# A change to a kernel

A Trainium2 kernel in raw Bass. Each change is traced through the code before it is run; then its result is given, and at the end why.

## The inputs

From the reference program:

~~~python
D_MODEL = 1024
BATCH = 1
SEQ = 256
DEPTH = 2
N_MIXERS = 2
N_META = 16
GRID_W = 64
NA_KH = 8
NA_KW = 16
NA_HEADS = 16
NA_HEAD_DIM = D_MODEL // NA_HEADS
DA_HEADS = 8
DA_HEAD_DIM = D_MODEL // (2 * DA_HEADS)
T5_BUCKETS = 32
T5_MAX_DIST = 128
Q_BLOCK = 128
D_FF = int(math.ceil(8 * D_MODEL / 3 / 128)) * 128
FFN_RES = 0.5
RMS_EPS = 1e-6
N_A_LAYERS = (DEPTH + 1) // 2
N_B_LAYERS = DEPTH // 2
DEPTH_2 = 1
CHUNK = 64
RW_HEADS = 8
RW_HEAD_DIM = 64
RW_WIDTH = RW_HEADS * RW_HEAD_DIM
RW_DECAY_LORA = 64
RW_AAA_LORA = 64
RW_GATE_LORA = 128
RW_GN_EPS = 64e-5
ML_HEADS = 4
ML_HEAD_DIM = 128
ML_WIDTH = ML_HEADS * ML_HEAD_DIM
ML_CONV = 4
ML_NORM_EPS = 1e-5
N_BRANCH = 2
PEER_HEADS = 8
PEER_KEYS = 128
PEER_EXPERTS = PEER_KEYS * PEER_KEYS
PEER_QDIM = 256
PEER_HALF = PEER_QDIM // 2
PEER_TOPK = 16
PEER_TOKEN_BLOCK = 128
RW_COLS = 3 * RW_WIDTH + RW_DECAY_LORA + RW_AAA_LORA + RW_GATE_LORA
ML_COLS = 4 * ML_WIDTH + 2 * ML_HEADS
GATE_COLS = N_BRANCH * D_MODEL
def setup_inputs(seed=0):
    out = dict(first_inputs(seed))
    for name, value in second_inputs(seed + 1).items():
        if name != "x":
            out[name + "_2"] = value
    return out
def setup_inputs(seed=0):
    import zlib
    import numpy as np
    out = dict(_drawn_inputs(seed))
    spreads = {}
    factors = {'da_subln_g': 4.03,
     'norm1_g_2': 6.213,
     'rw_a0_2': 6.694,
     'rw_k_k_2': 36.72,
     'rw_k_a_2': 5.085,
     'rw_gn_w_2': 64.0,
     'rw_gn_b_2': 64.0,
     'ml_conv_q_b_2': 200.0,
     'ml_conv_k_b_2': 200.0,
     'ml_b_i_2': 64.0,
     'ml_norm_w_2': 64.0,
     'gate_b_2': 8.0,
     'norm2_g_2': 50.24,
     'final_g_2': 21.571,
     'rw_w0_2': 4.647,
     'rw_w_up_2': 8.0,
     'ml_conv_q_w_2': 8.0,
     'ml_conv_k_w_2': 8.0,
     'ml_b_f_2': 21.501,
     'peer_w_q_2': 3.575,
     'peer_sub_keys_2': 3.46,
     'peer_u_2': 4.238,
     'peer_v_2': 3.545}
    for name, (base, spread) in spreads.items():
        noise = np.random.default_rng([zlib.crc32(name.encode()), seed]).standard_normal(out[name].shape)
        drawn = base * np.exp(spread * noise) if base else spread * noise
        out[name] = __import__('jax').numpy.asarray(drawn.astype(out[name].dtype))
    for name, factor in factors.items():
        out[name] = (out[name] * factor).astype(out[name].dtype)
    return out
~~~

## The kernel

This version passes the check below. Parts that the changes do not touch are left out, as marked.

~~~python
import math
from contextlib import ExitStack
import numpy as np
import concourse.bass as bass
from concourse import mybir
F32 = mybir.dt.float32
F32R = mybir.dt.float32r
U32 = mybir.dt.uint32
ALU = mybir.AluOpType
ACT = mybir.ActivationFunctionType
AX = mybir.AxisListType
P = 128
D = 1024
KD = D // P
SEQ = 256
META = 16
T = SEQ + META
# ... lines 18 to 25 left out
CH = 64
NCH = SEQ // CH
# ... lines 28 to 40 left out
EARLY = 40
# ... lines 42 to 67 left out
        self.base = 0
# ... lines 69 to 117 left out
def program(nc, a, out, dump=None):
    dump = dump or {}
    with ExitStack() as whole:
        def sb_in(ctx, name, shape, dt=F32):
            return ctx.enter_context(nc.sbuf_tensor(name, shape, dt))
        def tally(name):
            return Tally(whole.enter_context(nc.semaphore(name)))
        ps = whole.enter_context(nc.psum_tensor("ps", [P, 8, 512], F32))
# ... lines 126 to 179 left out
        def pe_linear(pe, w, parts, rhs, kt, ntok, nbuf, bank0=0):
            per_item, nparts = w.cols // P, parts[0].shape[1]
            for i, slot, turn in grouped(pe, w.n, SLOTS):
                pe.wait_ge(lo_done.sem, i + (w.first + 1))
                for t in range(per_item):
                    within, k = divmod(slot * per_item + t, kt)
                    m = turn * (SLOTS * per_item // kt) + within
                    bank = bank0 + within % nbuf
# ... lines 188 to 204 left out
KEY_TILES = [(0, 96), (96, 80), (176, 96)]
QUERY_TILES = [(0, 128), (144, 128)]
META_AT = 128
NA_KEYS = [(0, 176), (96, 176)]
UNITS = 16
TERMS = ((0, 0), (0, 1), (1, 0))
META_BATCHES = [(0, 12), (12, 4)]
def first_block(nc, a, env):
    whole, sb_in, ps, h2, cols, W, col, ident, ones = (
        env[x] for x in ("whole", "sb_in", "ps", "h", "cols", "W", "col", "ident", "ones"))
    ring, ring_full, hi_done, lo_done, loaded = (env[x] for x in ("ring", "ring_full", "hi_done", "lo_done", "loaded"))
    V, A = nc.vector, nc.scalar
# ... lines 217 to 237 left out
    v_turned, v_kept = flags("v_turned", "v_kept")
    (q_scaled, scored, softened, exped, summed_up, normed, turned, turn_kept, pv_done, o_hi_done, o_lo_done) = flags(
        "q_scaled", "scored", "softened", "exped", "summed_up", "normed", "turned", "turn_kept", "pv_done",
        "o_hi_done", "o_lo_done")
    bias_in = flags("bias_in_0", "bias_in_1", "bias_in_2")
    meta_in, meta_zero, m_scored, m_shifted, m_exped, m_normed, m_turned, m_kept, m_pv, m_hi, m_lo = flags(
# ... lines 244 to 247 left out
    with ExitStack() as ctx:
        base = nc.sbuf_base
        y, inv_y, w_in_parts = handed_on(nc, base)
        sb_in(ctx, "y_space", [P, KD, T])
        parts = [sb_in(ctx, "w_hi", [P, SLOTS, SLOT_COLS], F32R)]
        sb_in(ctx, "inv_space", [P, T])
        spare = sb_in(ctx, "spare", [P, (W_IN_PARTS_AT - (nc.sbuf_base - base)) // 4])
        x = [sb_in(ctx, f"x_{part}", [P, KD, T], F32R) for part in ("hi", "lo")]
        h = sb_in(ctx, "h_first", [P, KD, 2 * (P + META)])
        assert base + W_IN_PARTS_AT + 2 * N_SPLIT * D * 4 <= nc.sbuf_base
        parts.append(sb_in(ctx, "w_lo", [P, SLOTS, SLOT_COLS], F32R))
        sq = sb_in(ctx, "sq", [P, KD, T])
        std, inv_h = sb_in(ctx, "std", [P, T]), sb_in(ctx, "inv_h", [P, T])
        eps = col("eps", 0)
        region = nc.sbuf_base
        rows = sb_in(ctx, "rows_a", [P, N_ROWS_A])
        qk = sb_in(ctx, "qk", [P, 2 * KD, T])
        v = sb_in(ctx, "v", [96, 3, D])
        bias = sb_in(ctx, "bias", [P, 3, 2, 352])
# ... lines 267 to 275 stand in the diff
        small = sb_in(ctx, "small", [P, 104])
        region_end = nc.sbuf_base
        top, total, inv = small[:, 0:6], small[:, 6:12], small[:, 12:18]
        ratio, lam, sub_g, m_top = small[:, 21:22], small[:, 22:30], small[:, 30:31], small[0:META, 32:44]
# ... lines 280 to 282 left out
        at = region
        hidden, spots = [], {}
        for part in ("hi", "lo"):
            hidden.append(nc.alloc_sbuf_tensor_at(f"hidden_{part}", [P, KF, T], F32R, offset=at))
# ... lines 287 to 307 left out
        def halves(t):
            return t.rearrange("p (b t) -> p b t", t=P + META)[:, :, 0:P]
# ... lines 310 to 321 stand in the diff
        def gathered_by(b):
            return 2 * b
        def ahead_of(b):
            return 2
        def sp_program(sp):
# ... lines 327 to 330 left out
            def bias_of(i, m):
                if m >= 3:
                    sp.wait_ge(softened, UNITS * i + 2 * m - 4)
                elif m == 0:
                    sp.wait_ge(used, first[("na_v", "da_v")[i]])
                nk = (176 * 2, T)[i]
                sp.dma_start(bias[:, m % 3, :, 0:nk], a[("na_bias", "da_bias")[i]][m]).then_inc(bias_in[m % 3], 16)
# ... lines 338 to 361 left out
        def pe_program(pe):
# ... lines 363 to 454 left out
            def attention(i, b):
# ... lines 456 to 477 left out
                def turn_v(side):
                    pe.wait_ge(taken, taken_before[f"{kind}_v"] + (5 if side == 0 else V_ITEMS[i]))
                    for tile, (t0, n) in enumerate(KEY_TILES):
                        bank, at, heads = turned_place(local, side, tile)
                        for m in range(heads):
                            mm = nc.tensor.transpose(ps[0:n, bank, at + P * m:at + P * m + P], v_t[:, 4 * side + m, t0:t0 + n], ident[:, :])
                        mm.then_inc(v_turned, 1)
                base = UNITS * i
                taken_v, taken_qk = taken_before[f"{kind}_v"], taken_before[f"{kind}_qk"]
                def scores(u):
                    m, tile = unit(u)
# ... lines 489 to 503 stand in the diff
                    pe.wait_ge(normed, base + u + 1)
                    if u >= 1:
                        pe.wait_ge(turn_kept, base + u)
                    if local:
                        key0 = NA_KEYS[tile][0]
                        for j in range(2):
                            k0, nk = KEY_TILES[tile + j]
                            for e in range(2):
                                at = 256 * j + P * e
                                mm = nc.tensor.transpose(ps[0:nk, 4, at:at + P], probs[:, u % 3, e, k0 - key0:k0 - key0 + nk], ident[:, :])
                    else:
                        for j, (k0, nk) in enumerate(KEY_TILES):
                            mm = nc.tensor.transpose(ps[0:nk, 4, P * j:P * j + P], probs[:, u % 3, 0, k0:k0 + nk], ident[:, :])
                    mm.then_inc(turned, 1)
                def pv(u):
                    m, tile = unit(u)
                    pe.wait_ge(turn_kept, base + u + 1)
# ... lines 521 to 533 stand in the diff
                            pe.wait_ge(o_taken, u)
                        if m >= 6:
                            pe.wait_ge(v_kept, 12 + m - 5)
                        for j, (_k0, nk) in enumerate(KEY_TILES):
                            mm = nc.tensor.matmul(ps[:, 5, 0:P], probs_t[0:nk, u % 3, P * j:P * j + P], v[0:nk, j, P * m:P * m + P],
                                                  start=(j == 0), stop=(j == 2))
                    mm.then_inc(pv_done, 1)
# ... lines 541 to 551 stand in the diff
                    if batch:
                        pe.wait_ge(m_lo, batch)
                    for hd in range(META_BATCHES[batch][1]):
                        at = META * hd
                        mm = nc.tensor.transpose(ps[0:META, 6, at:at + META], meta_p[:, 0, at:at + META], ident[0:META, 0:META])
                    mm.then_inc(m_turned, 1)
                def meta_pv(batch):
                    h0, nh = META_BATCHES[batch]
                    pe.wait_ge(m_kept, batch + 1)
                    for hd in range(nh):
                        e = hd % 2
                        mm = nc.tensor.matmul(ps[64 * e:64 * e + 64, 6, META * (hd // 2):META * (hd // 2) + META],
# ... lines 564 to 578 stand in the diff
                            if slot == at + 2:
                                meta_pv(batch)
                n0 = qk_items[i]
# ... lines 582 to 591 left out
                side_banks = (0, 1, 7)
                if local:
                    ntok = T
# ... lines 595 to 601 stand in the diff
                    for slot, ks in ((16, (0, 1)), (17, (2, 3)), (18, (4,)), (19, (5,)), (20, (6, 7))):
                        for k in ks:
                            o_step(k)
                        beside(slot)
                else:
                    ntok = SEQ
                    late0 = qk_items[1] + 16
                    def o_turn(m):
# ... lines 610 to 623 stand in the diff
                        for tile, (t0, nk) in enumerate(KEY_TILES):
# ... lines 625 to 636 stand in the diff
                    pv(12)
                    turn(15)
                    pv(13)
                    o_turn(0)
                    o_turn(1)
                    pv(14)
                    o_step(0)
                    pv(15)
# ... lines 645 to 648 left out
                for m in range(3, KD):
                    bank = 0 if m == 7 else m - 1
# ... lines 651 to 662 left out
        def act_program(act):
            def split_hi(n):
                if n >= n_items:
# ... lines 666 to 668 left out
                    A.activation(w_in_parts[0][:, ahead, :], ring[:, ahead, 0:D], ACT.Copy).then_inc(hi_done.sem, 1)
# ... lines 670 to 673 left out
                A.activation(parts[0][:, n % SLOTS, 0:width[n]], ring[:, n % SLOTS, 0:width[n]], ACT.Copy).then_inc(hi_done.sem, 1)
            def y_square(b, m, bank, shift):
                if shift is None:
                    A.activation(sq[:, m, 0:stream(b)[1]], ps[:, bank, 0:stream(b)[1]], ACT.Square).then_inc(y_squared, 1)
                else:
                    A.activation(sq[:, m, 0:stream(b)[1]], ps[:, bank, 0:stream(b)[1]], ACT.Square, bias=shift).then_inc(y_squared, 1)
            def warm(func):
                A.activation(spare[:, 0:1], eps, func)
            def boundary(b, n_next):
                stem, ntok = stream(b)
                if b:
# ... lines 685 to 687 left out
                    A.activation(std[:, 0:ntok], ps[:, 6, 0:ntok], ACT.Sqrt, scale=1.0 / D, bias=eps).then_inc(y_std, 1)
                if b == 6:
                    return
                if b in RAISED:
                    act.wait_ge(y_std, b)
                    if b == 5:
                        A.activation(to_rows(inv_h[:, 0:SEQ]), by_columns(std[:, 0:SEQ]), ACT.Square, scale=math.sqrt(EPS * D / P)).then_inc(eps_squared, 1)
# ... lines 695 to 717 left out
                if b:
                    A.activation(inv_h[:, 0:ntok], ps[:, 7, 0:ntok], ACT.Sqrt, scale=1.0 / D).then_inc(h_std, 1)
                else:
                    A.activation(inv_h[:, 0:ntok], ps[:, 7, 0:ntok], ACT.Sqrt, scale=1.0 / D, bias=eps).then_inc(h_std, 1)
# ... lines 722 to 724 left out
            def ffn(n, b):
                ntok = tokens_of(n)
                n0, taken0 = first[f"gate_up_{n}"], taken_before[f"gate_up_{n}"]
                def take_hidden(j):
                    act.wait_ge(producted, KF * n + j + 1)
                    A.activation(hidden[0][:, j, 0:ntok], product[:, j % 2, 0:ntok], ACT.Copy).then_inc(hidden_hi, 1)
# ... lines 731 to 751 left out
            def attention(i, b):
                kind, local = ("na", "da")[i], i == 0
                base = UNITS * i
# ... lines 755 to 758 left out
                def keep_v(side):
                    for tile, (_t0, n) in enumerate(KEY_TILES):
                        bank, at, heads = turned_place(local, side, tile)
                        act.wait_ge(v_turned, 6 * i + 3 * side + tile + 1)
                        A.activation(v[0:n, tile, 512 * side:512 * side + P * heads], ps[0:n, bank, at:at + P * heads], ACT.Copy).then_inc(v_kept, 1)
# ... lines 764 to 768 left out
                def exps(u):
                    act.wait_ge(softened, base + u + 1)
                    if u >= 3:
                        act.wait_ge(turned, base + u - 2)
                    b3 = u % 3
                    nk = 176 if local else T
                    for e in range(2):
                        done = A.activation(probs[:, b3, e, 0:nk], logits[:, u % 2, e, 0:nk], ACT.Exp, scale=-1.0,
                                            bias=top[:, 2 * b3 + e:2 * b3 + e + 1], accum_out=total[:, 2 * b3 + e:2 * b3 + e + 1])
# ... lines 778 to 800 stand in the diff
                    A.activation(sq[:, u % 2, 0:P], o_tok[:, tile, P * m:P * m + P], ACT.Square,
                                 accum_out=sums[:, tile, m:m + 1]).then_inc(sub_squared, 1)
                def meta_exp(batch):
                    n = META * META_BATCHES[batch][1]
                    act.wait_ge(m_shifted, batch + 1)
                    A.activation(meta_p[:, 0, 0:n], meta_p[:, 1, 0:n], ACT.Exp, scale=-1.0).then_inc(m_exped, 1)
                def meta_keep(batch):
                    n = META * META_BATCHES[batch][1]
# ... lines 809 to 811 left out
                    A.activation(meta_t[32:32 + META, 0:n], ps[0:META, 6, 0:n], ACT.Copy).then_inc(m_kept, 1)
                def meta_hi(batch):
                    h0, nh = META_BATCHES[batch]
                    act.wait_ge(m_pv, batch + 1)
                    A.activation(o_parts[0][:, h0 // 2:(h0 + nh) // 2, META_AT:META_AT + META],
                                 ps[:, 6, 0:META * nh // 2].rearrange("p (m q) -> p m q", q=META), ACT.Copy).then_inc(m_hi, 1)
                for slot in range(21 if local else 16):
# ... lines 819 to 821 left out
                        keep_v(slot)
                    if 0 <= slot - 2 < UNITS:
# ... lines 824 to 831 stand in the diff
                                meta_exp(batch)
                            if slot == at + 1:
# ... lines 834 to 838 left out
                if not local:
                    def root(heads):
                        act.wait_ge(sub_squared, 2 * heads.stop)
                        A.activation(sub_root[:, :, heads], sums[:, :, heads], ACT.Sqrt, scale=1.0 / 128, bias=eps).then_inc(sub_std, 1)
                    def turned_hi(m):
                        act.wait_ge(o_turned, m + 1)
                        A.activation(o_parts[0][:, m, 0:SEQ], ps[:, 2 + m % 2, 0:SEQ], ACT.Copy, scale=sub_g).then_inc(o_hi_done, 1)
# ... lines 846 to 879 left out
        def dve_program(dve):
            link = Chain(dve, Tally(v_link))
            def split_lo(n):
                if n >= n_items:
# ... lines 884 to 886 left out
                    V.tensor_tensor(w_in_parts[1][:, ahead, :], ring[:, ahead, 0:D], w_in_parts[0][:, ahead, :].bitcast(F32),
                                    ALU.subtract).then_inc(lo_done.sem, 1)
# ... lines 889 to 915 left out
            def boundary(b, n_next):
# ... lines 917 to 924 left out
                def new_h(k):
# ... lines 926 to 932 left out
                    if b == 5:
                        add = V.tensor_tensor(to_rows(h2[:, k, :]), by_columns(y[:, k, 0:SEQ]),
                                              halves(h[:, k, :]).rearrange("p b (c r) -> p b c r", r=4), ALU.add)
                    else:
                        add = V.tensor_tensor(stem[:, k, 0:ntok], y[:, k, 0:ntok], stem[:, k, 0:ntok], ALU.add)
# ... lines 938 to 1005 left out
            def attention(i, b):
                kind, local = ("na", "da")[i], i == 0
                base = UNITS * i
                n0, taken0 = first[f"{kind}_v"], taken_before[f"{kind}_v"]
                def keep_v(side):
                    for tile, (_t0, n) in enumerate(KEY_TILES):
                        bank, at, heads = turned_place(local, side, tile)
                        row = ROWS_A["b_v"][0] + 512 * side
                        dve.wait_ge(v_turned, 6 * i + 3 * side + tile + 1)
                        V.tensor_tensor(v[0:n, tile, 512 * side:512 * side + P * heads], ps[0:n, bank, at:at + P * heads],
                                        rows[0:n, row:row + P * heads], ALU.add).then_inc(v_kept, 1)
# ... lines 1017 to 1026 left out
                else:
# ... lines 1028 to 1033 left out
                    link(V.tensor_tensor(lam[:, 6:7], lam[:, 5:6], lam[:, 4:5], ALU.subtract))
                    link(V.tensor_scalar(lam[:, 7:8], lam[:, 6:7], -lambda_init(i), None, ALU.add))
                n0 = qk_items[i]
                def take_qk(slot):
# ... lines 1038 to 1040 left out
                    if local:
                        V.tensor_tensor(qk[:, slot, :], src, inv_h[:, :], ALU.mult).then_inc(q_scaled, 1)
                        dve.wait_ge(q_scaled, slot + 1)
                        V.tensor_scalar(qk[:, slot, :], qk[:, slot, :], col("b_qk", KD * key + m), 1.0 if key else 0.125, ALU.add, ALU.mult).then_inc(taken, 1)
                    elif key:
                        V.tensor_tensor(qk[:, slot, :], src, inv_h[:, :], ALU.mult).then_inc(taken, 1)
                    else:
                        V.scalar_tensor_tensor(out=qk[:, slot, :], in0=src, scalar=0.125, in1=inv_h[:, :], op0=ALU.mult, op1=ALU.mult).then_inc(taken, 1)
                def soften(u):
# ... lines 1050 to 1063 stand in the diff
                    b3 = u % 3
                    two = slice(2 * b3, 2 * b3 + 2)
                    dve.wait_ge(exped, base + u + 1)
                    own = two if local else slice(2 * (u % 4), 2 * (u % 4) + 2)
                    V.reciprocal((inv if local else inv_da)[:, own], total[:, two]).then_inc(summed_up, 1)
                    dve.wait_ge(summed_up, base + u + 1)
                    if local:
                        V.tensor_tensor(probs[:, b3, :, 0:176], probs[:, b3, :, 0:176], inv[:, two].unsqueeze(2).broadcast_to([P, 2, 176]),
                                        ALU.mult).then_inc(normed, 1)
                    else:
                        link(V.scalar_tensor_tensor(out=ratio, in0=inv_da[:, 2 * (u % 4) + 1:2 * (u % 4) + 2], scalar=lam[:, 7:8], in1=total[:, 2 * b3:2 * b3 + 1],
# ... lines 1075 to 1085 stand in the diff
                    V.tensor_scalar(o_tok[:, tile, P * m:P * m + P], ps[:, 5, 0:P], inv_da[:, 2 * (u % 4):2 * (u % 4) + 1], None, ALU.mult).then_inc(o_taken, 1)
                def meta_shift(batch):
                    h0, nh = META_BATCHES[batch]
                    n = META * nh
                    raw, wide = meta_p[:, 0, 0:n], [META, nh, META]
# ... lines 1091 to 1097 stand in the diff
                                    raw.rearrange("p (h k) -> p h k", k=META), ALU.subtract).then_inc(m_shifted, 1)
                def meta_norm(batch):
                    nh = META_BATCHES[batch][1]
                    p_m = meta_p[:, 0, 0:META * nh].rearrange("p (h k) -> p h k", k=META)
# ... lines 1102 to 1104 left out
                    V.tensor_tensor(p_m, p_m, m_top[:, 0:nh].unsqueeze(2).broadcast_to([META, nh, META]), ALU.mult).then_inc(m_normed, 1)
                def meta_lo(batch):
                    h0, nh = META_BATCHES[batch]
                    spot = (slice(None), slice(h0 // 2, (h0 + nh) // 2), slice(META_AT, META_AT + META))
                    dve.wait_ge(m_hi, batch + 1)
                    V.tensor_tensor(o_parts[1][spot], ps[:, 6, 0:META * nh // 2].rearrange("p (m q) -> p m q", q=META), o_parts[0][spot].bitcast(F32),
                                    ALU.subtract).then_inc(m_lo, 1)
                for slot in range(21 if local else 16):
                    if slot < 16:
                        take_qk(slot)
                    if slot == 1:
# ... lines 1116 to 1131 stand in the diff
                        for batch, at in enumerate((12, 16)):
                            if slot == at:
                                meta_norm(batch)
                            if slot == at + 2:
                                meta_lo(batch)
                if not local:
# ... lines 1138 to 1141 left out
                    def keep_late_v(n):
# ... lines 1143 to 1146 left out
                        V.tensor_copy(v[0:80, 1, at:at + P], ps[0:80, 6 + n, P:2 * P]).then_inc(v_kept, 1)
# ... lines 1148 to 1150 left out
                    def scale_heads(quarter):
                        two = slice(2 * quarter, 2 * quarter + 2)
                        for tile in range(2):
                            part = o_tok[:, tile, 256 * quarter:256 * quarter + 256].rearrange("p (m c) -> p m c", c=P)
# ... lines 1155 to 1161 stand in the diff
                    norm(14)
                    take_late_v(0)
# ... lines 1164 to 1171 left out
                    take_o(12)
                    scale_heads(1)
                    take_o(13)
                    scale_heads(2)
                    turned_lo(0)
                    take_o(14)
# ... lines 1178 to 1267 left out
def mixers(nc, a, env, keep, past_inputs):
    whole, sb_in, ps, h, cols, W, col, ident, ones = (
        env[x] for x in ("whole", "sb_in", "ps", "h", "cols", "W", "col", "ident", "ones"))
    ring, ring_full, hi_done, lo_done, load_stage = (env[x] for x in ("ring", "ring_full", "hi_done", "lo_done", "load_stage"))
    V, A = nc.vector, nc.scalar
    w = W["w_in"]
    DV = P + 1
    AFTER, NOT_BEFORE, LEVEL, LEVEL_T, EYE = 0, 1, 2, 8, 9
    H4 = [P, 4, SEQ]
    def flags(*names):
        return [whole.enter_context(nc.semaphore("x_" + n)) for n in names]
# ... lines 1279 to 1282 left out
    base = nc.sbuf_base
# ... lines 1284 to 1288 left out
    with ExitStack() as c:
# ... lines 1290 to 1334 left out
        def over(name, shape, at, dt=F32):
# ... lines 1336 to 1358 left out
        scores, scores_t = over("ml_scores", [P, 8, CH], ldinv_at), over("ml_scores_t", [P, 8, CH], ldinv_at + 8 * CH * 4)
# ... lines 1360 to 1370 left out
        before, until = ld[:, :, :, 0:CH], ld[:, :, :, 1:CH + 1]
# ... lines 1372 to 1399 left out
        def pe_program(pe):
# ... lines 1401 to 1580 left out
            def qk():
# ... lines 1582 to 1690 left out
        def act_program(act):
# ... lines 1692 to 1729 left out
            def kk_sum():
                act.wait_ge(zs_done, 6)
                for m in range(4):
                    done = A.activation(sqk[:, m, :], k_bar[:, m, :], ACT.Square, scale=col("k_k", m))
# ... lines 1734 to 1737 left out
            def decay():
                for m in range(4):
                    done = A.activation(sqk[:, m, :], a_gate[:, m, :], ACT.Identity, scale=col("k_a", m), bias=one_less[:, 14 + m:15 + m])
# ... lines 1741 to 1898 left out
        def dve_program(dve):
# ... lines 1900 to 1973 left out
            def hats_r():
                dve.wait_ge(zs_done, 10)
                for m in range(4):
                    done = V.scalar_tensor_tensor(out=sqk[:, m, :], in0=r[:, m, :], scalar=col("r_k", m), in1=k_bar[:, m, :], op0=ALU.mult, op1=ALU.mult)
# ... lines 1978 to 1981 left out
            def bonus():
                dve.wait_ge(s["bonus_sum"], 1)
                for two in range(2):
                    done = V.tensor_tensor(bv[:, 2 * two:2 * two + 2, :], ps[:, 6 + two, :].rearrange("p (m t) -> p m t", m=2), v[:, 2 * two:2 * two + 2, :], ALU.mult)
                done.then_inc(s["bv_done"], 1)
            def prod(ch):
                for n in range(3):
                    at = 3 * ch + n
                    dve.wait_ge(s["prod"], at + 1)
                    bank = 2 + at % 4
# ... lines 1992 to 2001 left out
            def take_level(n):
# ... lines 2003 to 2005 left out
                for ch in (2 * pair, 2 * pair + 1):
                    done = V.tensor_tensor(blocks(level_l[:, ch, :]), blocks(lm[:, ch, 0, :]), mask(LEVEL + lv, 4), ALU.mult)
# ... lines 2008 to 2034 left out
            wide = lambda t: t.unsqueeze(2).broadcast_to([P, NCH * 4, CH])
# ... lines 2036 to 2074 left out
            def if_max():
                dve.wait_ge(s["wide_ready"], 1)
                V.tensor_reduce(e8(w_max), ps[:, 6:8, :].rearrange("p e (g t) -> p e g t", t=CH), AX.X, ALU.max)
                for e in range(2):
                    half = slice(64 * e, 64 * e + 64)
                    done = V.tensor_tensor(weight[half, :, :], blocks(ps[half, 6 + e, :]), causal[half, :].unsqueeze(1).broadcast_to([CH, 8, CH]), ALU.add)
# ... lines 2081 to 2087 left out
            def if_exp():
                for e in range(2):
                    half = slice(64 * e, 64 * e + 64)
                    V.tensor_copy(m_in_own[half], e8(m_in)[half, e, :])
                    done = V.tensor_copy(m_out_own[half], e8(m_out)[half, e, :])
# ... lines 2093 to 2099 left out
            def qk():
# ... lines 2101 to 2107 left out
            def local(ch):
# ... lines 2109 to 2112 left out
                for hd in range(MH):
                    m, e = divmod(hd, 2)
                    done = V.scalar_tensor_tensor(out=ml_state[:, 4 * (ch + 1) + hd, :], in0=ml_state[:, 4 * ch + hd, :],
# ... lines 2116 to 2119 left out
            def mix_in(ch):
                dve.wait_ge(s["mixed_in"], ch + 1)
                link(V.tensor_copy(mix[:, 2 * ch:2 * ch + 2, :], ps[:, 6, 0:2 * DV].rearrange("p (m v) -> p m v", m=2)))
                for m in range(2):
                    n = 2 * ch + m
                    done = V.scalar_tensor_tensor(out=mix[:, n, :], in0=ps[:, 7, DV * m:DV * m + DV], scalar=inter[:, n:n + 1], in1=mix[:, n, :],
# ... lines 2126 to 2144 left out
            def ml_out():
                dve.wait_ge(s["ln_back"], 1)
                dve.wait_ge(s["so_done"], 1)
                for hd in range(MH):
                    m, e = divmod(hd, 2)
                    done = V.scalar_tensor_tensor(out=so[:, hd, :], in0=ps[:, 6 + e, 256 * m:256 * m + 256], scalar=col("ml_w", hd), in1=so[:, hd, :],
# ... lines 2151 to 2286 left out
def project(nc, a, env, y, gates, inputs, past_inputs, parts):
    whole, sb_in, ps, h, W, col, ones = (env[x] for x in ("whole", "sb_in", "ps", "h", "W", "col", "ones"))
    ring, ring_full, hi_done, lo_done, load_stage, loaded = (env[x] for x in ("ring", "ring_full", "hi_done", "lo_done", "load_stage", "loaded"))
    V, A = nc.vector, nc.scalar
    w = W["project"]
    NB = PROJECT_PARTS
    def flags(*names):
        return [whole.enter_context(nc.semaphore("j_" + n)) for n in names]
# ... lines 2295 to 2297 left out
    with ExitStack() as c:
# ... lines 2299 to 2409 left out
        def dve_program(dve):
# ... lines 2411 to 2437 left out
            for item, name in enumerate(PROJECT[:16]):
# ... lines 2439 to 2444 left out
                done = range(at, at + (4 if name == "A3" else 1 if kind == "B" else 0))
# ... lines 2446 to 2486 left out
    for name, shape, dt in places:
# ... lines 2488 to 2492 left out
    sb_in, tally, ps, h, ring, W, ident, ones = (env[x] for x in ("sb_in", "tally", "ps", "h", "ring", "W", "ident", "ones"))
# ... lines 2494 to 2497 left out
    V, A = nc.vector, nc.scalar
# ... lines 2499 to 2861 left out
        qk = np.stack([weight_tiles(w[:, 0:D]), weight_tiles(w[:, D:2 * D])], 1)
        qk = qk.reshape(2 * KD, P, KD * P)
# ... lines 2864 to 2868 left out
    row, column = order // GRID, order % GRID
# ... lines 2870 to 2876 left out
    halves = [full[:, P * n:P * n + P, k0:k0 + nk] for n, (k0, nk) in enumerate(NA_KEYS)]
# ... lines 2878 to 2922 left out
    row, column = np.arange(CH)[:, None], np.arange(CH)[None, :]
# ... lines 2924 to 2931 left out
    at = np.arange(P)
# ... lines 2933 to 2948 left out
~~~

## The check

Each version is built for the chip and then run in the instruction-level simulator with its race detector on. The run must end, and the outputs must be finite and agree with the reference within bounds. A version can fail by a data race, a semaphore race, a deadlock, NaN or inf, wrong values, a read of memory that it has not written, or a refusal by the build. The simulator fills memory that was never written with NaN and refuses most reads of bytes that still belong to an earlier tile. The race detector takes semaphore waits and drains, with what follows from them, as order. Queue order serves between TensorE's matmuls and transposes, except in the row-tile case below; on another engine it does not order a compute instruction's write after an earlier compute instruction's read, whatever the distance. It also counts as data races, when nothing orders them, two engines on one PSUM bank and 32-partition quadrant, reads included; two matmuls from different row tiles of one tiling mode into one bank and quadrant; and two Pool instructions in which different Q7 cores both read or both write the same 16 partitions, the cores being counted from each operand's start partition. A wait on an engine's compute instruction covers its earlier compute instructions. Most reads of SBUF or PSUM bytes last written under another tensor's name are refused, padding included.

## Change 1, to the kernel above

~~~diff
--- before.py
+++ after.py
@@ -267,9 +267,10 @@
         logits = sb_in(ctx, "logits", [P, 2, 2, T])
         probs = sb_in(ctx, "probs", [P, 3, 2, T])
         probs_t = sb_in(ctx, "probs_t", [96, 3, 512])
-        o_parts = [sb_in(ctx, "o_hi", [P, KD, T], F32R)]
+        o_wide = [sb_in(ctx, "o_hi", [P, KD * T + META], F32R)]
         v_t = nc.alloc_sbuf_tensor_at("v_t", [P, KD, T], F32, offset=nc.sbuf_base)
-        o_parts.append(sb_in(ctx, "o_lo", [P, KD, T], F32R))
+        o_wide.append(sb_in(ctx, "o_lo", [P, KD * T + META], F32R))
+        o_parts = [wide[:, 0:KD * T].rearrange("p (k t) -> p k t", t=T) for wide in o_wide]
         meta_bias = sb_in(ctx, "meta_bias", [META, NA_HEADS * META])
         meta_t = sb_in(ctx, "meta_t", [80, 12 * META])
         meta_p = sb_in(ctx, "meta_p", [META, 2, 12 * META])
@@ -310,12 +311,16 @@
         def unit(u):
             return u // 2, u % 2
         V_ITEMS = (8, 6)
+        PV_PAIRS = {**{2 * m + 6: m for m in range(6)}, 18: 6, 19: 7}
         def turned_place(local, side, tile):
             if side == 0:
                 return 2 + tile, 0, 4
             if local:
                 return 5 + tile, 0, 4
             return (5, 0, 2) if tile == 0 else (5, 256, 2) if tile == 1 else (7, 0, 2)
+        def scores_at(local, tile):
+            return (2, 176 * tile) if local else (2 + 4 * tile, 0)
+        META_SCORES_IN = (6, 2)
         FIRST_SPLITS = {0: 0, 2: 1, 7: 2}
         FIRST_TILES = ((0, (0, 1, 2)), (1, (0, 1, 2)), (0, (3, 4, 5, 6, 7)), (1, (3, 4, 5, 6, 7)), (2, range(KD)))
         EARLY_HEADS = 6
@@ -489,15 +494,16 @@
                     pe.wait_ge(taken, taken_qk + 2 * m + 2)
                     q0 = QUERY_TILES[tile][0]
                     key0, nk = NA_KEYS[tile] if local else (0, T)
-                    if u >= 1:
-                        pe.wait_ge(softened, base + u)
+                    if u < 2:
+                        pe.wait_ge(v_kept, 6 * i + (3 if local else 6))
                     else:
-                        pe.wait_ge(v_kept, 6 * i + 3)
-                    if local and u in (11, 15):
-                        pe.wait_ge(m_shifted, 1 + u // 15)
+                        pe.wait_ge(softened, base + (2 * m if local else u - 1))
+                    if local and u == 14:
+                        pe.wait_ge(m_shifted, 2)
+                    bank, at = scores_at(local, tile)
                     for e in range(2):
                         half = slice(64 * e, 64 * e + 64)
-                        mm = nc.tensor.matmul(ps[:, 2 + e, 0:nk], qk[half, 2 * m, q0:q0 + P], qk[half, 2 * m + 1, key0:key0 + nk], start=True, stop=True)
+                        mm = nc.tensor.matmul(ps[:, bank + e, at:at + nk], qk[half, 2 * m, q0:q0 + P], qk[half, 2 * m + 1, key0:key0 + nk], start=True, stop=True)
                     mm.then_inc(scored, 1)
                 def turn(u):
                     tile = u % 2
@@ -521,13 +527,13 @@
                     if u == 0:
                         pe.wait_ge(v_kept, 6 * i + 6)
                     if local:
-                        if u >= 1:
-                            pe.wait_ge(o_lo_done, u)
+                        if m:
+                            pe.wait_ge(o_lo_done, m)
                         for e in range(2):
                             for j in range(2):
                                 nk = KEY_TILES[tile + j][1]
                                 at, vc = 256 * j + P * e, 64 * (2 * m + e)
-                                mm = nc.tensor.matmul(ps[64 * e:64 * e + 64, 5, 0:P], v[0:nk, tile + j, vc:vc + 64], probs_t[0:nk, u % 2, at:at + P],
+                                mm = nc.tensor.matmul(ps[64 * e:64 * e + 64, 5, P * tile:P * tile + P], v[0:nk, tile + j, vc:vc + 64], probs_t[0:nk, u % 3, at:at + P],
                                                       start=(j == 0), stop=(j == 1), skip_group_check=True)
                     else:
                         if u >= 1:
@@ -541,11 +547,13 @@
                 def meta_scores(batch):
                     h0, nh = META_BATCHES[batch]
                     pe.wait_ge(taken, taken_qk + h0 + nh)
-                    pe.wait_ge(softened, 11 + 4 * batch)
+                    if batch:
+                        pe.wait_ge(softened, 14)
                     for hd in range(nh):
                         m, e = divmod(h0 + hd, 2)
                         half, mt = slice(64 * e, 64 * e + 64), slice(META_AT, META_AT + META)
-                        mm = nc.tensor.matmul(ps[0:META, 2 + e, META * (hd // 2):META * (hd // 2) + META], qk[half, 2 * m, mt], qk[half, 2 * m + 1, mt], start=True, stop=True)
+                        at = META * (hd // 2)
+                        mm = nc.tensor.matmul(ps[0:META, META_SCORES_IN[batch] + e, at:at + META], qk[half, 2 * m, mt], qk[half, 2 * m + 1, mt], start=True, stop=True)
                     mm.then_inc(m_scored, 1)
                 def meta_turn(batch):
                     pe.wait_ge(m_normed, batch + 1)
@@ -564,15 +572,19 @@
                                               v[0:80, 1, 64 * (h0 + hd):64 * (h0 + hd) + 64], meta_t[:, META * hd:META * hd + META], start=True, stop=True)
                     mm.then_inc(m_pv, 1)
                 def beside(slot):
-                    if 0 <= slot - 2 < UNITS:
+                    if slot % 2 == 0 and 0 <= slot - 2 < UNITS:
                         scores(slot - 2)
-                    if 0 <= slot - 4 < UNITS:
+                        scores(slot - 1)
+                    if local and slot in PV_PAIRS:
+                        pv(2 * PV_PAIRS[slot])
+                        pv(2 * PV_PAIRS[slot] + 1)
+                    if not local and 0 <= slot - 4 < UNITS:
                         pv(slot - 4)
                     if 0 <= slot - 3 < UNITS:
                         turn(slot - 3)
                     if local:
                         for batch, at in enumerate((12, 16)):
-                            if slot == at:
+                            if slot == at and batch == 0:
                                 meta_scores(batch)
                             if slot == at + 1:
                                 meta_turn(batch)
@@ -595,7 +607,8 @@
                     def o_step(k):
                         if k == 0:
                             pe.wait_ge(taken, taken_qk + 16)
-                        pe.wait_ge(o_lo_done, 2 * k + 2)
+                            meta_scores(1)
+                        pe.wait_ge(o_lo_done, k + 1)
                         if k in (0, 6):
                             pe.wait_ge(m_lo, 1 + k // 6)
                         side_by_side(n0, side_banks, k, ntok, o_parts)
@@ -610,14 +623,14 @@
                         if m % 2 == 0:
                             pe.wait_ge(sub_scaled, m // 2 + 1)
                         if m >= 2:
-                            pe.wait_ge(o_lo_done, UNITS + m - 1)
+                            pe.wait_ge(o_lo_done, KD + m - 1)
                         else:
                             pe.wait_ge(softened, base + UNITS)
                         for tile in range(2):
                             mm = nc.tensor.transpose(ps[:, 2 + m % 2, P * tile:P * tile + P], o_tok[:, tile, P * m:P * m + P], ident[:, :])
                         mm.then_inc(o_turned, 1)
                     def o_step(k):
-                        pe.wait_ge(o_lo_done, UNITS + k + 1)
+                        pe.wait_ge(o_lo_done, KD + k + 1)
                         side_by_side(n0, side_banks, k, ntok, o_parts)
                     def turn_late_v(n):
                         pe.wait_ge(taken, taken_qk + 16 + n + 1)
@@ -625,12 +638,13 @@
                             mm = nc.tensor.transpose(ps[0:nk, 6 + n, P * tile:P * tile + P], v_t[:, 6 + n, t0:t0 + nk], ident[:, :])
                         mm.then_inc(late_v, 1)
                     scores(14)
+                    scores(15)
                     pe.wait_ge(taken, taken_qk + 15)
                     whole_item(late0, 0, T, x)
                     turn(13)
-                    scores(15)
                     pe.wait_ge(taken, taken_qk + 16)
                     whole_item(late0 + 1, 1, T, x)
+                    pe.wait_ge(softened, base + UNITS)
                     turn_late_v(0)
                     turn(14)
                     turn_late_v(1)
@@ -778,23 +792,20 @@
                     done.then_inc(exped, 1)
                 def keep_turned(u):
                     act.wait_ge(turned, base + u + 1)
-                    spare_t = 2 if local else 3
-                    if u >= spare_t:
-                        act.wait_ge(pv_done, base + u - spare_t + 1)
+                    if u >= 3:
+                        act.wait_ge(pv_done, base + u - 2)
                     if local:
                         for j in range(2):
                             nk = KEY_TILES[u % 2 + j][1]
-                            done = A.activation(probs_t[0:nk, u % 2, 256 * j:256 * j + 256], ps[0:nk, 4, 256 * j:256 * j + 256], ACT.Copy)
+                            done = A.activation(probs_t[0:nk, u % 3, 256 * j:256 * j + 256], ps[0:nk, 4, 256 * j:256 * j + 256], ACT.Copy)
                     else:
                         outer = lambda t: t.rearrange("p (a q) -> p a q", a=4)[:, 0:3:2, :]
                         A.activation(outer(probs_t[:, u % 3, :]), outer(ps[0:96, 4, :]), ACT.Copy)
                         done = A.activation(probs_t[0:80, u % 3, P:2 * P], ps[0:80, 4, P:2 * P], ACT.Copy)
                     done.then_inc(turn_kept, 1)
-                def o_hi(u):
-                    m, tile = unit(u)
-                    q0 = QUERY_TILES[tile][0]
-                    act.wait_ge(pv_done, u + 1)
-                    A.activation(o_parts[0][:, m, q0:q0 + P], ps[:, 5, 0:P], ACT.Copy).then_inc(o_hi_done, 1)
+                def o_hi(m):
+                    act.wait_ge(pv_done, 2 * m + 2)
+                    A.activation(halves(o_wide[0][:, T * m:T * m + 2 * (P + META)]), ps[:, 5, 0:2 * P].rearrange("p (b t) -> p b t", t=P), ACT.Copy).then_inc(o_hi_done, 1)
                 def sub_square(u):
                     m, tile = unit(u)
                     act.wait_ge(o_taken, u + 1)
@@ -824,8 +835,11 @@
                         exps(slot - 2)
                     if 0 <= slot - 3 < UNITS:
                         keep_turned(slot - 3)
-                    if 0 <= slot - 4 < UNITS:
-                        (o_hi if local else sub_square)(slot - 4)
+                    if local:
+                        if slot in PV_PAIRS:
+                            o_hi(PV_PAIRS[slot])
+                    elif 0 <= slot - 4 < UNITS:
+                        sub_square(slot - 4)
                     if local:
                         for batch, at in enumerate((12, 16)):
                             if slot == at:
@@ -1050,14 +1064,15 @@
                     m, tile = unit(u)
                     b3 = u % 3
                     nk = 176 if local else T
-                    dve.wait_ge(scored, base + u + 1)
+                    dve.wait_ge(scored, base + (2 * m + 2 if local else u + 1))
                     if tile == 0:
                         dve.wait_ge(bias_in[m % 3], 16 * (m // 3 + 1 + (3, 3, 2)[m % 3] * i))
                     if u >= 2:
                         dve.wait_ge(exped, base + u - 1)
+                    bank, at = scores_at(local, tile)
                     for e in range(2):
                         add = bias[:, m % 3, tile, 176 * e:176 * e + 176] if local else bias[:, m % 3, tile, 0:T]
-                        done = V.tensor_tensor_reduce(out=logits[:, u % 2, e, 0:nk], in0=ps[:, 2 + e, 0:nk], in1=add, scale=-1.0, scalar=3.0e38, op0=ALU.add, op1=ALU.min,
+                        done = V.tensor_tensor_reduce(out=logits[:, u % 2, e, 0:nk], in0=ps[:, bank + e, at:at + nk], in1=add, scale=-1.0, scalar=3.0e38, op0=ALU.add, op1=ALU.min,
                                                       accum_out=top[:, 2 * b3 + e:2 * b3 + e + 1])
                     done.then_inc(softened, 1)
                 def norm(u):
@@ -1075,11 +1090,10 @@
                                                     op0=ALU.mult, op1=ALU.mult))
                         V.scalar_tensor_tensor(out=probs[:, b3, 0, :], in0=probs[:, b3, 1, :], scalar=ratio, in1=probs[:, b3, 0, :],
                                                op0=ALU.mult, op1=ALU.add).then_inc(normed, 1)
-                def o_lo(u):
-                    m, tile = unit(u)
-                    q0 = QUERY_TILES[tile][0]
-                    dve.wait_ge(o_hi_done, u + 1)
-                    V.tensor_tensor(o_parts[1][:, m, q0:q0 + P], ps[:, 5, 0:P], o_parts[0][:, m, q0:q0 + P].bitcast(F32), ALU.subtract).then_inc(o_lo_done, 1)
+                def o_lo(m):
+                    dve.wait_ge(o_hi_done, m + 1)
+                    V.tensor_tensor(halves(o_wide[1][:, T * m:T * m + 2 * (P + META)]), ps[:, 5, 0:2 * P].rearrange("p (b t) -> p b t", t=P),
+                                    halves(o_wide[0][:, T * m:T * m + 2 * (P + META)]).bitcast(F32), ALU.subtract).then_inc(o_lo_done, 1)
                 def take_o(u):
                     m, tile = unit(u)
                     dve.wait_ge(pv_done, base + u + 1)
@@ -1091,7 +1105,7 @@
                     dve.wait_ge(m_scored, batch + 1)
                     dve.wait_ge(meta_in, 16)
                     by_e = lambda t: t.rearrange("p (m e k) -> p e m k", e=2, k=META)
-                    link(V.tensor_tensor(by_e(raw), ps[0:META, 2:4, 0:n // 2].rearrange("p e (m k) -> p e m k", k=META),
+                    link(V.tensor_tensor(by_e(raw), ps[0:META, META_SCORES_IN[batch]:META_SCORES_IN[batch] + 2, 0:n // 2].rearrange("p e (m k) -> p e m k", k=META),
                                          by_e(meta_bias[:, META * h0:META * h0 + n]), ALU.add))
                     link(V.tensor_reduce(m_top[:, 0:nh], raw.rearrange("p (h k) -> p h k", k=META), AX.X, ALU.max))
                     V.tensor_tensor(meta_p[:, 1, 0:n].rearrange("p (h k) -> p h k", k=META), m_top[:, 0:nh].unsqueeze(2).broadcast_to(wide),
@@ -1116,16 +1130,21 @@
                         inverse(b)
                     if 2 <= slot < 2 + KD:
                         lower(b, slot - 2)
+                    if local and slot == 16:
+                        meta_shift(1)
                     if 0 <= slot - 2 < UNITS:
                         soften(slot - 2)
-                    if local and slot in (12, 16):
-                        meta_shift(slot // 16)
+                    if local and slot == 12:
+                        meta_shift(0)
                     if slot < 16:
                         split_lo(n0 + slot + 4)
                     if local and slot == 0:
                         keep_v(1)
-                    if 0 <= slot - 4 < UNITS:
-                        (o_lo if local else take_o)(slot - 4)
+                    if local:
+                        if slot in PV_PAIRS:
+                            o_lo(PV_PAIRS[slot])
+                    elif 0 <= slot - 4 < UNITS:
+                        take_o(slot - 4)
                     if 0 <= slot - 2 < UNITS:
                         norm(slot - 2)
                     if local:
@@ -1155,7 +1174,7 @@
                             done = V.tensor_tensor(part, part, sub_inv[:, tile, two].unsqueeze(2).broadcast_to([P, 2, P]), ALU.mult)
                         done.then_inc(sub_scaled, 1)
                     def turned_lo(m):
-                        dve.wait_ge(o_hi_done, UNITS + m + 1)
+                        dve.wait_ge(o_hi_done, KD + m + 1)
                         V.scalar_tensor_tensor(out=o_parts[1][:, m, 0:SEQ], in0=ps[:, 2 + m % 2, 0:SEQ], scalar=sub_g, in1=o_parts[0][:, m, 0:SEQ].bitcast(F32),
                                                op0=ALU.mult, op1=ALU.subtract).then_inc(o_lo_done, 1)
                     soften(14)
~~~

### Trace

1. Hunks in order.
   - Allocation: `o_hi` and `o_lo` grow by META columns, and `o_parts` become views of them.
   - Helpers: `PV_PAIRS`, `scores_at`, `META_SCORES_IN`.
   - `scores`: new waits on `v_kept`, `softened` and `m_shifted`. Local tiles share banks 2,3 at columns 0 and 176. The da tiles use banks 2,3 and 6,7.
   - `pv`: both local tiles go into bank 5, with `probs_t` indexed `u % 3` and an `o_lo_done` wait of m.
   - `meta_scores`: batch 0 in banks 6,7, batch 1 in banks 2,3 inside `o_step(0)`.
   - `beside`: paired scores and pv.
   - `o_step`/`o_turn`/`turned_lo`: counts move from UNITS to KD.
   - da tail: `scores(15)` earlier, and a `softened` wait before `turn_late_v(0)`.
   - ACT: `keep_turned` and `o_hi(m)`. DVE: `soften`, `o_lo(m)`, `meta_shift` order.

2. Does the wide slice stay in bounds? For m=7, T*m+288 = 1904+288 = 2192, and KD*T+META = 2176+16 = 2192, so it is exact. With t=144 and `0:P`, the written columns are T*m+0..127 and T*m+144..271, which are the query tiles 0 and 144. Row m+1 starts at T*m+272 and is untouched. Columns 128..143 come from `meta_hi` and `meta_lo`, and `o_step` waits `m_lo` for them. Every byte that side_by_side reads is written under `o_hi`/`o_lo`. `v_t` shares the base of `o_lo`. Its transposes precede `v_kept` 6, which `pv(0)` waits for, and `o_lo(0)` follows `pv_done`. Growth is 128 bytes per partition, and the total cannot be formed from the printed lines.

3. Local scores: columns 0..175 and 176..351 fit in 512. Each bank holds a fixed row half (e=0 in bank 2, e=1 in bank 3), so different row tiles do not meet. A later `start=True` clears bits but not data, as the Trainium skill (PSUM) says, and nothing accumulates there. Could PE write tile 1 while DVE reads tile 0? `soften` waits `scored` 2m+2, so both tiles are in. `scores(2m)` waits `softened` 2m. For u<2, `v_kept` 3 frees banks 2,3,4. No overlap remains.

4. da scores: tile 0 in banks 2,3 and tile 1 in 6,7, 272 columns each. `softened` base+u-1 covers unit u-2, the last user of the same pair. Units 0 and 1 wait `v_kept` 12, which is 6 from na and 6 from da sides 0 and 1; side 1 used banks 5 and 7. ACT's `keep_v(slot)` takes its slot as the side, so it falls at slots 0 and 1, before `exps(0)`. The PE position of `turn_v(1)` is left out. Earlier ACT reads of banks 6,7 (the square roots) precede `keep_v` on that engine and are covered by the wait. The body of `inverse(b)` is left out; `take_qk(0)` already uses `inv_h`.

5. Local trips.
   - Slot 2: scores 0,1. DVE `soften(0)` waits 2, which is met. Slot 4: scores 2,3 wait `softened` 2, from DVE slot 3.
   - Slot 6: PE does scores 4,5 (softened 4, DVE slot 5), pv(0), pv(1) (turn_kept 2, ACT slot 4), turn(3) (normed 4, DVE slot 5). ACT: exps(4), keep_turned(3) waits pv_done 1, o_hi(0) waits 2. DVE: soften(4), o_lo(0), norm(4). No engine waits on its own later work.
   - Slot 8: pv(2) waits `o_lo_done` 1; keep_turned(5) waits pv_done 3, which is pv(2), issued before turn(5).

6. Last trips.
   - Slot 16: pv(10), pv(11), turn(13); keep_turned(13) waits pv_done 11. Slot 17: turn(14); keep_turned(14) waits pv_done 12, met.
   - Slot 18: pv(12), pv(13) need turn_kept 14 (ACT slot 17 gives 15); then turn(15), keep_turned(15) waits pv_done 13, o_hi(6), o_lo(6).
   - Slot 19: pv(14) waits `o_lo_done` 7, pv(15) turn_kept 16, both from slot 18.
   - `o_step`: slot 16 needs 2, slot 17 needs 4, slot 18 needs 5, slot 19 needs 6 (o_lo(5), slot 16), slot 20 needs 8 (slot 19). All are available.
   - `probs_t` has three slots; keep_turned(u) waits pv(u-3), so no slot is overwritten early.

7. Bank 5: tile 1 lands at 128..255. ACT reads only after pv_done 2m+2, DVE after `o_hi_done` m+1, and PE returns after `o_lo_done` m. Tile 1's `start` clears the bits of tile 0's already finished groups, which loses nothing. The read is [P,2,128] against a destination of the same shape. Both engines may read PSUM.

8. Meta batch 0, slot 12, banks 6,7: v side 1 was kept before `pv(0)`. 12 heads give 96 columns. `meta_shift(0)` reads them at DVE slot 12. `meta_turn(0)` overwrites bank 6 after `m_normed` 1, which is after that read and so orders the later bank 7 use in `o_step(0)` too. The removed softened wait guarded banks 2,3, no longer used by this batch.

9. Meta batch 1: `o_step(0)` issues it after `softened` 14, and `scores(14)` comes later at beside(16). DVE slot 16 runs `meta_shift(1)` first, then `soften(14)`; `scores(14)` waits `m_shifted` 2. Is there a cycle? The shift needs only `m_scored` 2 and `meta_in`. `o_step(0)` needs `o_lo_done` 1 and `m_lo` 1, from DVE slots 6 and 14. No cycle. Reuse of `meta_p` by batch 1 follows `meta_lo(0)`, hence `m_pv` 1 and the batch 0 readers.

10. da tail: `scores(14)` waits taken +16 and softened base+13. `scores(15)` waits base+14, given by DVE slot 15. `soften(15)` then has its input earlier than before. `turn_late_v(0)` writes bank 6 after softened base+16, closing the clash with unit 15's reads; bank 7 the same. Could that new wait hang? DVE must reach `soften(15)` without `late_v`. The lines after `take_late_v(0)` are left out; `take_late_v(1)` needs only the item that PE issues ahead of this wait. The printed lines show no cycle.

11. Counts: na now raises `o_hi_done` and `o_lo_done` 8 times. da uses KD+m+1, and `o_turn(m)` waits KD+m-1 for turned_lo(m-2), the last user of bank 2+m%2. Consistent on PE and DVE.

12. The riskiest new access is unit 15's read of banks 6,7 against the late v transposes, closed by `pe.wait_ge(softened, base + UNITS)`. The remaining doubt is hidden ordering: a hang in the da tail, or an unseen user of banks 6,7. The forecast is a pass.

Verdict before the run: it passes the check (chance of passing: 83 in 100).

### Result

The version passed the check. It also gave the right result on a Trainium2 chip.

## Why change 1 passed

A near version failed with a data race:

~~~text
PsumBankConflict: PSUM bank conflict (core 0): DVE READ(ps) and the earlier PE WRITE(ps) both use PSUM bank 2, partitions 0-31, and nothing orders them: the earlier instruction is PE instruction #1896 and engine DVE is only synchronized with PE instructions through #1895.
Prior Instruction I-2842 :  PE Matmult wait:S[f_v_kept]>=3 out=[dt.float32@ps_set+1200:[[4096, 128], [1, 176]]] in=[dt.float32@qk_set+368:[[4352, 64], [1, 176]], dt.float32@qk_set+144:[[4352, 64], [1, 128]]] start_tensor_calc=True stop_tensor_calc=True tile_size=(64, 128) tile_position=(0, 0) 
[cut]
~~~

From that version to this one (the hunks that bear on the fault; 8 others are left out):

~~~diff
--- before.py
+++ after.py
@@ -321,5 +321,5 @@
         def scores_at(local, tile):
             return (2, 176 * tile) if local else (2 + 4 * tile, 0)
-        META_SCORES_AT = 2 * 176
+        META_SCORES_IN = (6, 2)
         FIRST_SPLITS = {0: 0, 2: 1, 7: 2}
         FIRST_TILES = ((0, (0, 1, 2)), (1, (0, 1, 2)), (0, (3, 4, 5, 6, 7)), (1, (3, 4, 5, 6, 7)), (2, range(KD)))
@@ -495,8 +495,10 @@
                     q0 = QUERY_TILES[tile][0]
                     key0, nk = NA_KEYS[tile] if local else (0, T)
-                    if u >= 2:
-                        pe.wait_ge(softened, base + u - 1)
+                    if u < 2:
+                        pe.wait_ge(v_kept, 6 * i + (3 if local else 6))
                     else:
-                        pe.wait_ge(v_kept, 6 * i + (3 if local else 6))
+                        pe.wait_ge(softened, base + (2 * m if local else u - 1))
+                    if local and u == 14:
+                        pe.wait_ge(m_shifted, 2)
                     bank, at = scores_at(local, tile)
                     for e in range(2):
@@ -526,6 +528,6 @@
                         pe.wait_ge(v_kept, 6 * i + 6)
                     if local:
-                        if u >= 2:
-                            pe.wait_ge(o_lo_done, u - 1)
+                        if m:
+                            pe.wait_ge(o_lo_done, m)
                         for e in range(2):
                             for j in range(2):
@@ -547,10 +549,10 @@
                     pe.wait_ge(taken, taken_qk + h0 + nh)
                     if batch:
-                        pe.wait_ge(m_shifted, batch)
+                        pe.wait_ge(softened, 14)
                     for hd in range(nh):
                         m, e = divmod(h0 + hd, 2)
                         half, mt = slice(64 * e, 64 * e + 64), slice(META_AT, META_AT + META)
-                        at = META_SCORES_AT + META * (hd // 2)
-                        mm = nc.tensor.matmul(ps[0:META, 2 + e, at:at + META], qk[half, 2 * m, mt], qk[half, 2 * m + 1, mt], start=True, stop=True)
+                        at = META * (hd // 2)
+                        mm = nc.tensor.matmul(ps[0:META, META_SCORES_IN[batch] + e, at:at + META], qk[half, 2 * m, mt], qk[half, 2 * m + 1, mt], start=True, stop=True)
                     mm.then_inc(m_scored, 1)
                 def meta_turn(batch):
@@ -583,5 +585,5 @@
                     if local:
                         for batch, at in enumerate((12, 16)):
-                            if slot == at:
+                            if slot == at and batch == 0:
                                 meta_scores(batch)
                             if slot == at + 1:
@@ -606,5 +608,6 @@
                         if k == 0:
                             pe.wait_ge(taken, taken_qk + 16)
-                        pe.wait_ge(o_lo_done, 2 * k + 2)
+                            meta_scores(1)
+                        pe.wait_ge(o_lo_done, k + 1)
                         if k in (0, 6):
                             pe.wait_ge(m_lo, 1 + k // 6)
@@ -801,9 +804,7 @@
                         done = A.activation(probs_t[0:80, u % 3, P:2 * P], ps[0:80, 4, P:2 * P], ACT.Copy)
                     done.then_inc(turn_kept, 1)
-                def o_hi(u):
-                    m, tile = unit(u)
-                    q0 = QUERY_TILES[tile][0]
-                    act.wait_ge(pv_done, u + 1)
-                    A.activation(o_parts[0][:, m, q0:q0 + P], ps[:, 5, P * tile:P * tile + P], ACT.Copy).then_inc(o_hi_done, 1)
+                def o_hi(m):
+                    act.wait_ge(pv_done, 2 * m + 2)
+                    A.activation(halves(o_wide[0][:, T * m:T * m + 2 * (P + META)]), ps[:, 5, 0:2 * P].rearrange("p (b t) -> p b t", t=P), ACT.Copy).then_inc(o_hi_done, 1)
                 def sub_square(u):
                     m, tile = unit(u)
@@ -1064,5 +1065,5 @@
                     b3 = u % 3
                     nk = 176 if local else T
-                    dve.wait_ge(scored, base + u + 1)
+                    dve.wait_ge(scored, base + (2 * m + 2 if local else u + 1))
                     if tile == 0:
                         dve.wait_ge(bias_in[m % 3], 16 * (m // 3 + 1 + (3, 3, 2)[m % 3] * i))
@@ -1090,9 +1091,8 @@
                         V.scalar_tensor_tensor(out=probs[:, b3, 0, :], in0=probs[:, b3, 1, :], scalar=ratio, in1=probs[:, b3, 0, :],
                                                op0=ALU.mult, op1=ALU.add).then_inc(normed, 1)
-                def o_lo(u):
-                    m, tile = unit(u)
-                    q0 = QUERY_TILES[tile][0]
-                    dve.wait_ge(o_hi_done, u + 1)
-                    V.tensor_tensor(o_parts[1][:, m, q0:q0 + P], ps[:, 5, P * tile:P * tile + P], o_parts[0][:, m, q0:q0 + P].bitcast(F32), ALU.subtract).then_inc(o_lo_done, 1)
+                def o_lo(m):
+                    dve.wait_ge(o_hi_done, m + 1)
+                    V.tensor_tensor(halves(o_wide[1][:, T * m:T * m + 2 * (P + META)]), ps[:, 5, 0:2 * P].rearrange("p (b t) -> p b t", t=P),
+                                    halves(o_wide[0][:, T * m:T * m + 2 * (P + META)]).bitcast(F32), ALU.subtract).then_inc(o_lo_done, 1)
                 def take_o(u):
                     m, tile = unit(u)
@@ -1106,5 +1106,5 @@
                     dve.wait_ge(meta_in, 16)
                     by_e = lambda t: t.rearrange("p (m e k) -> p e m k", e=2, k=META)
-                    link(V.tensor_tensor(by_e(raw), ps[0:META, 2:4, META_SCORES_AT:META_SCORES_AT + n // 2].rearrange("p e (m k) -> p e m k", k=META),
+                    link(V.tensor_tensor(by_e(raw), ps[0:META, META_SCORES_IN[batch]:META_SCORES_IN[batch] + 2, 0:n // 2].rearrange("p e (m k) -> p e m k", k=META),
                                          by_e(meta_bias[:, META * h0:META * h0 + n]), ALU.add))
                     link(V.tensor_reduce(m_top[:, 0:nh], raw.rearrange("p (h k) -> p h k", k=META), AX.X, ALU.max))
@@ -1131,8 +1131,10 @@
                     if 2 <= slot < 2 + KD:
                         lower(b, slot - 2)
+                    if local and slot == 16:
+                        meta_shift(1)
                     if 0 <= slot - 2 < UNITS:
                         soften(slot - 2)
-                    if local and slot in (12, 16):
-                        meta_shift(slot // 16)
+                    if local and slot == 12:
+                        meta_shift(0)
                     if slot < 16:
                         split_lo(n0 + slot + 4)
~~~

The new layout puts both local tiles of a head pair in banks 2 and 3, through `(2, 176 * tile)`. Separate columns do not help. By the Trainium skill's PSUM page and the check's rule, two engines conflict on a shared bank and 32-partition quadrant, reads included.

In the near version `soften(u)` waited `scored` for `base + u + 1`. DVE could then read unit 0 while PE wrote unit 1 into the same bank.

The message fits this. The PE write starts at `ps_set+1200`, which is 1024 + 176, so bank 2, column 176: tile 1, e=0. It carries `f_v_kept>=3`, the wait of the first two local units. DVE is synchronized only through PE #1895, and #1896 is the conflicting write. That the read is `soften(0)` is likely, since the message does not print the DVE instruction.

Now `2 * m + 2 if local` makes DVE wait for both tiles. In the other direction, `2 * m if local` holds PE until both tiles of the earlier head pair are softened. The near version's `base + u - 1` let unit 2 write while unit 1 could still be read; this follows from the code, and the message does not report it.

Bank 5 gets the same treatment: `act.wait_ge(pv_done, 2 * m + 2)` before the read and `pe.wait_ge(o_lo_done, m)` before reuse. Meta batch 1 in banks 2 and 3 is closed by `softened` 14 and `m_shifted` 2.

The trace in hindsight. The forecast was right. Step 3 decided it: it asked whether PE could write tile 1 while DVE reads tile 0, and closed that with `scored` 2m+2 and `softened` 2m, the very pair the near run concerns. Steps 7 to 9 closed bank 5 and the meta batches.

Step 12 names unit 15 and banks 6,7 as riskiest, whereas the near run failed on bank 2.

Step 10 rested on left-out lines for `take_late_v(1)` and for where `soften(15)` stands; step 4 left the position of `turn_v(1)` open. The pass settles the feared hang in the da tail and the doubt about an unseen user of banks 6,7.

To carry over. When a change packs two units' results into different columns of one PSUM bank, check that the reader on another engine waits for the last write of the whole pair, and that the next pair's first write waits for the last read of the previous one.
